# A change to a kernel

A Trainium2 kernel in Tile. Each change is traced through the code before it is run; then its result is given, and at the end why.

## The inputs

From the reference program:

~~~python
D_MODEL = 1024
BATCH = 1
SEQ = 256
DEPTH = 2
SSD_D_INNER = D_MODEL
SSD_HEADDIM = 64
SSD_HEADS = SSD_D_INNER // SSD_HEADDIM
SSD_GROUPS = 2
SSD_HPG = SSD_HEADS // SSD_GROUPS
SSD_STATE = 128
SSD_CONV = 4
SSD_CHUNK = 128
SSD_CONV_DIM = SSD_D_INNER + 2 * SSD_GROUPS * SSD_STATE
RET_HEADS = 4
RET_QK_DIM = 128
RET_HEAD_V = D_MODEL // RET_HEADS
RET_CHUNK = 128
ROPE_BASE = 10000.0
ATT_Q_HEADS = 16
ATT_KV_HEADS = 2
ATT_GROUP = ATT_Q_HEADS // ATT_KV_HEADS
ATT_HEAD_DIM = D_MODEL // ATT_Q_HEADS
WINDOW = 128
ATT_BLOCK = 128
REL_BUCKETS = 32
REL_MAX_EXACT = REL_BUCKETS // 2
REL_MAX_DIST = 128
N_BRANCH = 3
BRANCH_WIDTH = D_MODEL
D_FF = 2816
EPS = 1e-6
NEG = -1e30
IN_WIDTH = sum(IN_SPLIT_SIZES)
kernel_name = "hybrid_ssd_retention_swa_macaron"
~~~

The reference program's inputs, by name, type and shape:

~~~text
x: float32 [1, 256, 1024]
ffn1_pre_g: float32 [2, 1024]
ffn1_post_g: float32 [2, 1024]
w_ffn1_in: float32 [2, 1024, 5632]
w_ffn1_out: float32 [2, 2816, 1024]
mix_pre_g: float32 [2, 1024]
mix_post_g: float32 [2, 1024]
w_in: float32 [2, 1024, 10000]
conv_w: float32 [2, 4, 1536]
conv_b: float32 [2, 1536]
dt_bias: float32 [2, 16]
a_log: float32 [2, 16]
d_skip: float32 [2, 16]
ssd_norm_g: float32 [2, 1024]
ret_gn_g: float32 [2, 1024]
attn_sinks: float32 [2, 16]
rel_bias: float32 [32, 16]
b_gate: float32 [2, 3072]
w_branch: float32 [2, 3, 1024, 1024]
w_out: float32 [2, 1024, 1024]
ffn2_pre_g: float32 [2, 1024]
ffn2_post_g: float32 [2, 1024]
w_ffn2_in: float32 [2, 1024, 5632]
w_ffn2_out: float32 [2, 2816, 1024]
~~~

## The kernel

This version passes the check below. Parts that the changes do not touch are left out, as marked.

~~~python
import math
from contextlib import ExitStack
import numpy as np
import concourse.bass as bass
import concourse.tile as tile
from concourse import mybir
F32 = mybir.dt.float32
R = mybir.dt.float32r
AF = mybir.ActivationFunctionType
ALU = mybir.AluOpType
AX = mybir.AxisListType
P = 128
T = 256
NT = 2
D = 1024
DEPTH = 2
DFF = 2816
EPS = 1e-6
NEG = -1e30
KD = D // P
KF = DFF // P
NFC = DFF // 256
AK0, DT0, AQ0, RQ0, RK0 = 6672, 2560, 5648, 2576, 3088
RV0, RG0, XBC0, Z0, GATE0 = 3600, 4624, 1024, 0, 6928
WIN_COLS = [AQ0, AQ0 + 512, RQ0, RK0, RV0, XBC0, RV0 + 512, XBC0 + 512, RG0, XBC0 + 1024, RG0 + 512,
            GATE0 + 2 * D, GATE0 + 2 * D + 512, Z0, Z0 + 512,
            GATE0 + D, GATE0 + D + 512, GATE0, GATE0 + 512]
N4, N2, N1 = 17, 10, 6
DEBUG = 0
class Trunk:
    def __init__(self, ctx, tc, A, last=None):
        self.tc, self.nc, self.A = tc, tc.nc, A
        pool = lambda name, bufs, **k: ctx.enter_context(tc.tile_pool(name=name, bufs=bufs, **k))
        self.const = pool("const", 1)
        self.big = pool("big", 1)
        self.rawp = pool("raw", 4)
        self.hlp = pool("hl", 8)
        self.gp = pool("gain", 2)
        self.sm = pool("small", 3)
        self.dram = pool("dram", 1, space=bass.MemoryType.DRAM)
        self.acc = pool("acc", 5, space=bass.MemoryType.PSUM)
        self.pst = pool("pst", 3, space=bass.MemoryType.PSUM)
        self.gens = []
    def t4(self, shape, dtype=F32, name="t4"):
        return self.big.tile([P] + shape, dtype, tag="t4", name=name, bufs=N4)
    def t2(self, shape, dtype=F32, name="t2"):
        return self.big.tile([P] + shape, dtype, tag="t2", name=name, bufs=N2)
    def t1(self, shape, dtype=F32, name="t1"):
        return self.big.tile([P] + shape, dtype, tag="t1", name=name, bufs=N1)
    def split(self, hi, lo, src):
        nc = self.nc
        nc.scalar.copy(out=hi, in_=src)
        nc.vector.tensor_tensor(out=lo, in0=src, in1=hi.bitcast(F32), op=ALU.subtract)
    def units(self, w_ap, u, width=512, fine=False):
        nc = self.nc
        out = []
        for h in range(2):
            raw = self.rawp.tile([P, 2, width], F32, tag="raw", name="raw")
            nc.sync.dma_start(out=raw, in_=w_ap[2 * u + h].rearrange("p (k n) -> p k n", k=2))
            hl = self.hlp.tile([P, 2, 2, width], R, tag="hl", name="hl")
            if fine:
                for k in range(2):
                    self.split(hl[:, 0, k], hl[:, 1, k], raw[:, k])
            else:
                self.split(hl[:, 0], hl[:, 1], raw)
            out += [(hl[:, 0, k], hl[:, 1, k]) for k in range(2)]
        return out
    def mm3(self, ps, xh, xl, wh, wl, start, stop):
        mm = self.nc.tensor.matmul
        mm(ps, xh, wl, start=start, stop=False)
        mm(ps, xh, wh, start=False, stop=False)
        mm(ps, xl, wh, start=False, stop=stop)
    def gemm(self, xT, t, slots, width=512):
        ps = self.acc.tile([P, 512], F32, tag="acc", name="acc")
        n = len(slots)
        ts = slice(t * P, t * P + P)
        for k, (wh, wl) in enumerate(slots):
            x = xT[k // 2]
            self.mm3(ps[:, :width], x[:, k % 2, 0, ts], x[:, k % 2, 1, ts], wh, wl, k == 0, k == n - 1)
        return ps
    def gemmT(self, ps, xT, slots, c0):
        for k, (wh, wl) in enumerate(slots):
            x = xT[k // 2]
            cs = slice(c0, c0 + P)
            self.mm3(ps, wh[:, cs], wl[:, cs], x[:, k % 2, 0], x[:, k % 2, 1], k == 0, k == len(slots) - 1)
    def swiglu(self, a, b):
        nc = self.nc
        sl = self.t1([256], name="sl")
        nc.scalar.activation(out=sl, in_=a, func=AF.Silu)
        h = self.t1([256], name="h")
        nc.vector.tensor_tensor(out=h, in0=sl, in1=b, op=ALU.mult)
        return h
    def gain(self, name, l, off=0):
        g = self.gp.tile([P, D], F32, tag="gain", name="gain")
        self.nc.sync.dma_start(out=g, in_=self.A[name][l, off:off + D].partition_broadcast(P))
        return g
    def small(self, n=1, name="s"):
        return self.sm.tile([P, n], F32, tag=f"sm{n}_{name}", name=name)
    def rstd(self, ss, eps):
        nc = self.nc
        v = self.small(1, "v")
        nc.gpsimd.tensor_scalar(out=v, in0=ss[:, 0:1], scalar1=ss[:, 1:2], scalar2=eps, op0=ALU.add, op1=ALU.add)
        r = self.small(1, "r")
        nc.gpsimd.tensor_tensor(out=r, in0=v, in1=self.mhalf, op=ALU.pow)
        return r
    def sumsq(self, parts, scale):
        ss = self.small(2, "ss")
        for i, p in enumerate(parts):
            j = self.big.tile([P, 512], mybir.dt.bfloat16, tag="junk", bufs=1, name="junk")
            self.nc.scalar.activation(out=j, in_=p, func=AF.Square, scale=scale, accum_out=ss[:, i:i + 1])
        return ss
    def transposed(self, dst, src, t):
        nc = self.nc
        ts = slice(t * P, t * P + P)
        n = src.shape[-1] // P
        for q in range(0, n, 4):
            m = min(4, n - q)
            ps = self.pst.tile([P, 4, P], F32, tag="pst", name="pT")
            for j in range(m):
                nc.tensor.transpose(ps[:, j], src[:, (q + j) * P:(q + j + 1) * P], self.ident)
            for j in range(0, m, 2):
                d = dst[(q + j) // 2]
                self.split(d[:, :, 0, ts], d[:, :, 1, ts], ps[:, j:j + 2])
    def new_T(self, n, name):
        return [self.t4([2, 2, T], R, name) for _ in range(n)]
    def prenorm(self, xT, t, g):
        nc = self.nc
        x = self.x
        r = self.rstd(self.sumsq([x[:, t, 0:512], x[:, t, 512:1024]], 1.0 / 32), EPS)
        xn = self.t4([D], name="xn")
        for i in range(2):
            s = slice(512 * i, 512 * i + 512)
            nc.vector.scalar_tensor_tensor(out=xn[:, s], in0=x[:, t, s], scalar=r, in1=g[:, s],
                                           op0=ALU.mult, op1=ALU.mult)
        self.transposed(xT, xn, t)
    def postnorm(self, t, ps, g, scale, eps, out=False):
        nc = self.nc
        x = self.x
        yg = []
        for i in range(2):
            y = self.t2([512], name="yg")
            nc.vector.tensor_tensor(out=y, in0=ps[i], in1=g[:, 512 * i:512 * i + 512], op=ALU.mult)
            yg.append(y)
        r = self.rstd(self.sumsq(ps, scale / 32), eps)
        for i in range(2):
            s = slice(512 * i, 512 * i + 512)
            nc.vector.scalar_tensor_tensor(out=x[:, t, s], in0=yg[i], scalar=r, in1=x[:, t, s],
                                           op0=ALU.mult, op1=ALU.add)
            if out:
                nc.sync.dma_start(out=self.A["out"][0, t * P:t * P + P, s], in_=x[:, t, s])
    def pump(self):
        for g in list(self.gens):
            if next(g, "done") == "done":
                self.gens.remove(g)
    def finish(self, g):
        n = 0
        for r in g:
            assert r != "wait"
            n += 1
        if DEBUG:
            print("finish", n)
        if g in self.gens:
            self.gens.remove(g)
    def copy(self, out, in_):
        self.flip = not getattr(self, "flip", False)
        if self.flip:
            self.nc.scalar.copy(out=out, in_=in_)
        else:
            self.nc.vector.tensor_copy(out=out, in_=in_)
    def pbank(self, dtype=F32):
        return self.pst.tile([P, 4, P], dtype, tag="pst", name="pb")
    def setup(self):
        nc, A = self.nc, self.A
        self.ready = False
        self.first = None
        self.x = self.const.tile([P, NT, D], F32, name="x")
        self.load_x(0)
        self.mhalf = self.const.tile([P, 1], F32, name="mhalf")
        nc.gpsimd.memset(self.mhalf, -0.5)
        self.identr = self.const.tile([P, P], R, name="identr")
        ng = self.t1([P], name="ng")
        nc.sync.dma_start(out=ng, in_=A["c_ident"])
        nc.vector.tensor_copy(out=self.identr, in_=ng)
        self.ident = self.identr.bitcast(F32)
    def load_x(self, t):
        for i in range(2):
            s = slice(512 * i, 512 * i + 512)
            self.nc.sync.dma_start(out=self.x[:, t, s], in_=self.A["x"][0, t * P:t * P + P, s])
    def tables(self):
        nc, A = self.nc, self.A
        self.ready = True
        ld = lambda n, shape: self.const_load(n, shape)
        self.triur = self.const.tile([P, P], R, name="triur")
        ng = self.t1([P], name="ng")
        nc.sync.dma_start(out=ng, in_=A["c_triu"])
        nc.vector.tensor_copy(out=self.triur, in_=ng)
        self.triu = self.triur.bitcast(F32)
        self.ones = self.const.tile([P, 1], F32, name="ones")
        nc.gpsimd.memset(self.ones, 1.0)
        self.dmat = ld("c_dmat", [4, P])
        self.xi = ld("c_xi", [4, P])
        self.zeta = ld("c_zeta", [4])
        self.rope = ld("c_rope", [NT, 3, 64])
        self.revr = self.const.tile([P, P], R, name="revr")
        ng = self.t1([P], name="ng")
        nc.sync.dma_start(out=ng, in_=A["c_rev"])
        nc.vector.tensor_copy(out=self.revr, in_=ng)
        self.acs = [self.dram.tile([NT, 16, P], F32, name=f"acs{l}") for l in range(DEPTH)]
        oh = self.t4([384], name="oh")
        nc.sync.dma_start(out=oh[:32], in_=A["c_onehot"])
        rb = self.small(16, "rb")
        nc.sync.dma_start(out=rb[:32], in_=A["rel_bias"])
        nr = self.t4([384], name="nr")
        nc.sync.dma_start(out=nr[:16], in_=A["c_negrow"])
        ps = self.pst.tile([P, 512], F32, tag="pst", name="pb")
        nc.tensor.matmul(ps[:16, :384], rb[:32], oh[:32], start=True, stop=True)
        rows = self.t4([384], name="rows")
        nc.vector.tensor_tensor(out=rows[:16], in0=ps[:16, :384], in1=nr[:16], op=ALU.add)
        self.rows = self.dram.tile([16, 384], F32, name="rows")
        nc.sync.dma_start(out=self.rows, in_=rows[:16])
    def const_load(self, n, shape):
        t = self.const.tile([P] + shape, F32, name=n)
        self.nc.sync.dma_start(out=t, in_=self.A[n])
        return t
    def begin(self, gname, l):
        g = self.gain(gname, l)
        xT = self.new_T(4, "xT")
        return xT, lambda t: self.prenorm(xT, t, g)
    def ffn_out_slots(self, i, l):
        return sum((self.units(self.A[f"w_ffn{i}_out"][l], u, fine=u > 8) for u in range(11)), [])
    def close(self, order, gemm, gpost, scale, nxt):
        y = {}
        for n, t in order:
            y[t, n] = gemm(n, t)
            if n:
                self.postnorm(t, [y[t, 0], y[t, 1]], gpost, scale, 4 * EPS, nxt is None)
                if nxt:
                    nxt(t)
    def ffn(self, i, l, xT, nxt):
        nc, A = self.nc, self.A
        w = A[f"w_ffn{i}_in"][l]
        hT, slots = [], {}
        order = [(0, 0), (1, 0), (0, 1), (1, 1)] + [(c, t) for c in range(2, NFC) for t in range(NT)]
        for c, t in order:
            if c not in slots:
                slots[c] = self.units(w, 2 * c, fine=c < 2) + self.units(w, 2 * c + 1, fine=c < 2)
                hT += self.new_T(1, "hT")
            if self.first and c == 1:
                self.first = self.first() and None
            if c < 2:
                ps = self.gemm(xT, t, slots[c])
                h = self.swiglu(ps[:, 0:256], ps[:, 256:512])
                self.transposed(hT[c:c + 1], h, t)
            else:
                ps = self.acc.tile([P, 2, T], F32, tag="acc", name="acc")
                for j in range(2):
                    self.gemmT(ps[:, j], xT, slots[c], 256 * j + P * t)
                h = self.swiglu(ps[:, 0], ps[:, 1])
                self.split(hT[c][:, t, 0], hT[c][:, t, 1], h)
            if (c, t) == (2, 1) and not self.ready:
                self.tables()
        gpost = self.gain(f"ffn{i}_post_g", l)
        slots = self.ffn_out_slots(i, l)
        nxT, nx = nxt() if nxt else (None, None)
        self.close([(0, 0), (0, 1), (1, 0), (1, 1)],
                   lambda n, t: self.gemm(hT, t, slots[n * KF:n * KF + KF]), gpost, 2.0, nx)
        return nxT
    def bias_tile(self, h0):
        b = self.t4([4, 256], name="bias")
        src = bass.AP(self.rows.tensor, self.rows.offset + 384 * h0, [[1, P], [384, 4], [1, 256]])
        self.nc.sync.dma_start(out=b, in_=src)
        return b
    def att_kv(self, t, ps):
        nc, S = self.nc, self.S
        if t == 0:
            S["kT"] = self.t4([2, 2, T], R, "kT")
            S["av"] = self.t1([NT, P], name="av")
        k3 = ps[:, 0:P].rearrange("p (g d) -> p g d", g=2)
        kh = self.t1([2, 2, 64], R, name="kh")
        kl = self.t1([2, 2, 64], R, name="kl")
        for o in range(2):
            nc.scalar.copy(out=kh[:, :, o], in_=k3)
            nc.vector.tensor_tensor(out=kl[:, :, o], in0=k3, in1=kh[:, :, o].bitcast(F32), op=ALU.subtract)
        vn = self.t1([P], name="vn")
        nc.scalar.copy(out=vn, in_=ps[:, P:2 * P])
        pT = self.pbank()
        for g in range(2):
            for i, k in enumerate((kh, kl)):
                nc.tensor.matmul(pT[:, 2 * g + i], k[:, g].rearrange("p o d -> p (o d)"), self.revr,
                                 start=True, stop=True)
        self.copy(S["kT"][:, :, :, P - t * P:T - t * P], pT.rearrange("p (g o) n -> p g o n", g=2))
        pv = self.pbank()
        nc.tensor.matmul(pv[:, 0], self.revr.bitcast(F32), vn, start=True, stop=True)
        self.copy(S["av"][:, 1 - t], pv[:, 0])
    def att_q(self, g, t, ps):
        nc, S = self.nc, self.S
        ps = ps.rearrange("p (h d) -> p h d", h=8)
        qn = self.t4([8, 2, 64], R, "qn")
        nc.scalar.activation(out=qn[:, :, 0], in_=ps, func=AF.Copy, scale=0.125)
        nc.vector.scalar_tensor_tensor(out=qn[:, :, 1], in0=ps, scalar=0.125, in1=qn[:, :, 0].bitcast(F32),
                                       op0=ALU.mult, op1=ALU.subtract)
        q = self.t4([8, P], R, "qT")
        for h in range(0, 8, 4):
            pT = self.pbank(R)
            for j in range(4):
                nc.tensor.transpose(pT[:, j], qn[:, h + j].rearrange("p o d -> p (o d)"), self.identr)
            self.copy(q[:, h:h + 4], pT.bitcast(F32))
        S[f"aq{g}{t}"] = q
    def att(self, g):
        nc, S = self.nc, self.S
# ... lines 311 to 317 left out
        for hb in range(0, 8, 4):
            h0 = 8 * g + hb
            bias = self.bias_tile(h0)
            for t in range(NT):
# ... lines 322 to 326 left out
                for j in range(0, 4, 2):
                    pS = self.pst.tile([P, 2, 256], F32, tag="pst", name="pS")
# ... lines 329 to 362 left out
                po = self.pst.tile([P, 2, P], F32, tag="pst", name="po")
# ... lines 364 to 371 left out
    def rotate(self, key, t, ps):
        nc, S = self.nc, self.S
        ps = ps.rearrange("p (h o d) -> p h o d", h=4, o=2)
        a = self.t2([4, 2, 64], name="ra")
        b = self.t2([4, 2, 64], name="rb")
        cs = self.rope[:, t]
        nc.vector.tensor_tensor(out=a, in0=ps, in1=cs[:, 0].unsqueeze(1).unsqueeze(1).to_broadcast([P, 4, 2, 64]),
                                op=ALU.mult)
        for o in range(2):
            nc.vector.tensor_tensor(out=b[:, :, o], in0=ps[:, :, 1 - o],
                                    in1=cs[:, 1 + o].unsqueeze(1).to_broadcast([P, 4, 64]), op=ALU.mult)
        nc.vector.tensor_tensor(out=a, in0=a, in1=b, op=ALU.add)
        a = a.rearrange("p h o d -> p h (o d)")
        pT = self.pbank()
        for h in range(4):
            nc.tensor.transpose(pT[:, h], a[:, h], self.ident)
        q = S[f"{key}{t}"] = self.t2([4, P], name=key)
        self.copy(q, pT)
        if key == "rq" and t == 1:
            S["qx"] = self.t2([4, P], name="qx")
            nc.vector.tensor_tensor(out=S["qx"], in0=q, in1=self.xi, op=ALU.mult)
        if key == "rk" and t == 0:
            S["kz"] = self.t2([4, P], name="kz")
            nc.vector.tensor_tensor(out=S["kz"], in0=a, in1=self.zeta.unsqueeze(2).to_broadcast([P, 4, P]),
                                    op=ALU.mult)
    def ret(self):
        nc, S = self.nc, self.S
# ... lines 399 to 415 left out
        for h in range(0, 4, 2):
            pk = self.pst.tile([P, 2, 256], F32, tag="pst", name="pk")
# ... lines 418 to 422 left out
        for t in range(NT):
            y = self.t4([D], name="yret")
            for n in range(2):
# ... lines 426 to 428 left out
                po = self.pst.tile([P, 2, 256], F32, tag="pst", name="po")
# ... lines 430 to 446 left out
                for i in range(2):
                    h = 2 * n + i
                    tmp = self.t1([256], name="rt")
                    nc.vector.scalar_tensor_tensor(out=tmp, in0=po[:, i], scalar=mv[:, 2 * i:2 * i + 1],
                                                   in1=g[:, 256 * i:256 * i + 256], op0=ALU.subtract, op1=ALU.mult)
                    nc.scalar.activation(out=y[:, 256 * h:256 * h + 256], in_=tmp, func=AF.Copy,
                                         scale=r2[:, i:i + 1])
                yield
            S[f"y1{t}"] = y
    def silu2(self, ps, dtype=F32, name="gz"):
        nc = self.nc
        g = self.t2([512], name=name)
        nc.scalar.activation(out=g, in_=ps, func=AF.Tanh, scale=0.5)
        nc.vector.scalar_tensor_tensor(out=g, in0=g, scalar=1.0, in1=ps, op0=ALU.add, op1=ALU.mult)
        return g
    def decays(self, l, t, g):
        L = self.t4([8, P], name="L")
        a = self.acs[l]
        src = bass.AP(a.tensor, a.offset + (16 * t + 8 * g) * P, [[0, P], [1, 8 * P]])
        self.nc.sync.dma_start(out=L.rearrange("p h n -> p (h n)"), in_=src)
        return L
    def ssd_dt(self, l):
        nc, S = self.nc, self.S
        x = S["dt"]
        sm = lambda n: self.sm.tile([P, NT, 16], F32, tag="dt_" + n, bufs=1, name=n)
# ... lines 472 to 489 left out
        pa = self.pst.tile([P, NT, P], F32, tag="pst", name="pa")
# ... lines 491 to 495 left out
        pc = self.pst.tile([P, 512], F32, tag="pst", name="pc")
# ... lines 497 to 503 left out
        nc.vector.tensor_tensor(out=dx, in0=pc[:, 32:48], in1=nacs[:, 0], op=ALU.add)
        nc.scalar.activation(out=dx, in_=dx, func=AF.Exp)
        return dt, nacs, eo, dx
    def conv(self, i, ps):
        nc, S = self.nc, self.S
        for j in range(2):
            b = 2 * i + j
            if b % 4 == 0:
                c4 = self.t4([4, T], name="xc")
                S.setdefault("blk", []).extend(c4[:, n] for n in range(4))
            p = ps[:, j]
            w = self.cw[:, b]
            a = self.t1([T], name="ca")
            nc.scalar.activation(out=a, in_=p, func=AF.Identity, bias=w[:, 4:5], scale=w[:, 3:4])
            for d in (1, 2, 3):
                nc.vector.scalar_tensor_tensor(out=a[:, d:], in0=p[:, :T - d], scalar=w[:, 3 - d:4 - d],
                                               in1=a[:, d:], op0=ALU.mult, op1=ALU.add)
            th = self.t1([T], name="th")
            nc.scalar.activation(out=th, in_=a, func=AF.Tanh)
            nc.vector.scalar_tensor_tensor(out=S["blk"][b], in0=th, scalar=1.0, in1=a, op0=ALU.add, op1=ALU.mult)
        S[f"xbc{i}"] = True
    def ssd(self, l):
        nc, S = self.nc, self.S
# ... lines 527 to 535 left out
        for t in range(NT):
            for q in range(2):
                pp = self.pst.tile([P, 8, 64], F32, tag="pst", name="px")
# ... lines 539 to 547 left out
        B, C = blk[8:10], blk[10:12]
# ... lines 549 to 564 left out
        prev = self.t4([2, 512], name="prev")
        for g in range(2):
            ps = self.pst.tile([P, 512], F32, tag="pst", name="pp")
# ... lines 568 to 572 left out
        for t in range(NT):
            y = xsd[t].rearrange("p h d -> p (h d)")
            for g in range(2):
                L = nL
# ... lines 577 to 588 left out
                py = self.pst.tile([P, 8, 64], F32, tag="pst", name="py")
# ... lines 590 to 593 left out
                if t:
                    po = self.pst.tile([P, 8, 64], F32, tag="pst", name="po")
# ... lines 596 to 598 left out
                    nc.vector.tensor_tensor(out=tmp, in0=po,
                                            in1=eo[:, 8 * g:8 * g + 8].unsqueeze(2).to_broadcast([P, 8, 64]),
                                            op=ALU.mult)
                    nc.vector.tensor_tensor(out=ys, in0=ys, in1=tmp, op=ALU.add)
                while f"z{g}{t}" not in S:
                    yield "wait"
                ys = y[:, 512 * g:512 * g + 512]
                nc.vector.tensor_tensor(out=ys, in0=ys, in1=S.pop(f"z{g}{t}"), op=ALU.mult)
                yield
            r = self.rstd(self.sumsq([y[:, 0:512], y[:, 512:1024]], 1.0 / 32), 4 * EPS)
            for i in range(2):
                s = slice(512 * i, 512 * i + 512)
                nc.vector.scalar_tensor_tensor(out=y[:, s], in0=y[:, s], scalar=r, in1=self.gssd[:, s],
                                               op0=ALU.mult, op1=ALU.mult)
            S[f"y0{t}"] = y
            yield
    def mixer_consts(self, l):
        nc, A = self.nc, self.A
        c = lambda n, w: self.sm.tile([P] + w, F32, tag="mc_" + n, bufs=1, name=n)
        bc = lambda ap: ap.partition_broadcast(P)
        self.sink, self.ea, self.dsk, self.dtb = (c(n, [16]) for n in ("sink", "ea", "dsk", "dtb"))
        for t, n in ((self.sink, "attn_sinks"), (self.ea, "a_log"), (self.dsk, "d_skip"), (self.dtb, "dt_bias")):
            nc.sync.dma_start(out=t, in_=bc(A[n][l]))
        nc.scalar.activation(out=self.ea, in_=self.ea, func=AF.Exp)
        self.cw = c("cw", [12, 5])
        nc.sync.dma_start(out=self.cw, in_=A["w_conv"][l])
        nc.vector.tensor_scalar(out=self.cw, in0=self.cw, scalar1=0.5, scalar2=None, op0=ALU.mult)
    def mix(self, l, xT, nxt):
        nc, A = self.nc, self.A
        self.mixer_consts(l)
        gret = self.gain("ret_gn_g", l)
        self.gssd = self.gain("ssd_norm_g", l)
        S = self.S = {}
        att, ret, ssd = [self.att(g) for g in range(2)], [self.ret()], [self.ssd(l)]
        self.gens = att + ret + ssd
        W = lambda i: self.units(A["w_main"][l], 2 * i) + self.units(A["w_main"][l], 2 * i + 1)
        dtx = self.sm.tile([P, NT, 16], F32, tag="dt_x", bufs=1, name="dtx")
        skv = self.units(A["w_kvdt"][l], 0, 272) + self.units(A["w_kvdt"][l], 1, 272)
        def kvdt(t):
            ps = self.gemm(xT, t, skv, 272)
            nc.vector.tensor_tensor(out=dtx[:, t], in0=ps[:, 256:272], in1=self.dtb, op=ALU.add)
            self.att_kv(t, ps)
        def main(key, t, slots):
            ps = self.gemm(xT, t, slots)
            n = int(key[2]) if len(key) > 2 else 0
            if key[:2] == "aq":
                self.att_q(n, t, ps)
            elif key[:2] == "rv":
                if n == 0:
                    S[f"rv{t}"] = self.t4([D], name="rv")
                self.copy(S[f"rv{t}"][:, 512 * n:512 * n + 512], ps)
                S[f"rv{n}{t}"] = True
            elif key[:2] == "rg":
                g = self.silu2(ps)
                nc.vector.tensor_tensor(out=g, in0=g, in1=gret[:, 512 * n:512 * n + 512], op=ALU.mult)
                S[f"rg{n}{t}"] = g
            elif key[0] == "z":
                S[f"z{key[1]}{t}"] = self.silu2(ps)
            else:
                self.rotate(key, t, ps)
            self.pump()
        kvdt(0)
        s0 = W(0)
        main("aq0", 0, s0)
        kvdt(1)
        S["dt"] = dtx
        main("aq0", 1, s0)
        ci = 1
        for key in ("aq1", "rq", "rk", "rv0", "xbc0", "rv1", "xbc1", "rg0", "xbc2", "rg1"):
            slots = W(ci)
            ci += 1
            if key[0] == "x":
                c = int(key[3])
                for b in range(2):
                    ps = self.acc.tile([P, 2, T], F32, tag="acc", name="xbc")
# ... lines 674 to 680 left out
        acc = [self.t4([D], name="ysum") for t in range(NT)]
        ysT = self.new_T(4, "ysT")
        for m, gens in ((2, att), (1, ret), (0, ssd)):
# ... lines 684 to 691 left out
            for n in range(2):
                slots = W(ci)
                ci += 1
                for t in range(NT):
                    ps = self.gemm(xT, t, slots)
                    g = gate[n, t] = self.t2([512], name="gate")
                    nc.vector.tensor_tensor(out=g, in0=ps, in1=bg[:, 512 * n:512 * n + 512], op=ALU.add)
                    nc.scalar.activation(out=g, in_=g, func=AF.Tanh, scale=0.5)
                    self.pump()
                if n == 0:
# ... lines 702 to 711 left out
            for n, t in order:
# ... lines 713 to 722 left out
                self.pump()
        gpost = self.gain("mix_post_g", l)
        slots = sum((self.units(A["w_out"][l], u, fine=u > 1) for u in range(4)), [])
        nxT, nx = nxt() if nxt else (None, None)
        self.close([(0, 0), (1, 0), (0, 1), (1, 1)],
                   lambda n, t: self.gemm(ysT, t, slots[8 * n:8 * n + 8]), gpost, 1.0, nx)
        return nxT
def trunk(ctx, tc, A, stop=99):
    k = Trunk(ctx, tc, A)
    k.setup()
    xT, nx = k.begin("ffn1_pre_g", 0)
    nx(0)
    k.first = lambda: (k.load_x(1), nx(1))
    phases = []
    for l in range(DEPTH):
        phases += [(lambda l=l, **a: k.ffn(1, l, **a), "ffn1_pre_g", l), (lambda l=l, **a: k.mix(l, **a), "mix_pre_g", l),
                   (lambda l=l, **a: k.ffn(2, l, **a), "ffn2_pre_g", l)]
    phases = phases[:stop]
    for n, (f, _, _) in enumerate(phases):
        nxt = None
        if n + 1 < len(phases):
            nxt = lambda n=n: k.begin(*phases[n + 1][1:])
        xT = f(xT=xT, nxt=nxt)
def host(inputs):
    f = {n: np.asarray(v) for n, v in inputs.items()}
    out = {}
    def pack(w, width):
        return np.ascontiguousarray(w.reshape(DEPTH, -1, 2, P, width).transpose(0, 1, 3, 2, 4)).reshape(
            DEPTH, -1, P, 2 * width)
# ... lines 752 to 760 left out
    out["w_branch"] = pack(w, 512)
    w = f.pop("w_out").reshape(DEPTH, D, 2, 512).transpose(0, 2, 1, 3)
    out["w_out"] = pack(w, 512)
    cw = np.concatenate([f.pop("conv_w"), f.pop("conv_b")[:, None]], 1)
    out["w_conv"] = np.ascontiguousarray(cw.reshape(DEPTH, 5, 12, P).transpose(0, 3, 2, 1))
    out.update(f)
    out.update(consts())
    out["c_ident"] = np.eye(P, dtype=np.float32)
    return out
def consts():
    f = np.float32
    c = {}
    i = np.arange(P)
    c["c_triu"] = (i[:, None] <= i[None, :]).astype(f)
    c["c_rev"] = np.ascontiguousarray(np.eye(P, dtype=f)[::-1])
    lg = np.log(f(1) - np.exp2(f(-5) - np.arange(4, dtype=f))).astype(f)
    idx = i.astype(f)
    diff = idx[None, :] - idx[:, None]
    dm = np.where(diff[:, None] >= 0, np.exp(np.maximum(diff, 0)[:, None] * lg[None, :, None]), 0)
    c["c_dmat"] = np.ascontiguousarray((dm * f(P ** -0.5)).astype(f))
    xi = np.exp((idx + 1)[None, :] * lg[:, None]).astype(f)
    c["c_xi"] = np.ascontiguousarray(np.broadcast_to(xi, (P, 4, P)))
    c["c_zeta"] = np.exp((f(127) - idx)[:, None] * lg[None, :]).astype(f) * f(P ** -0.5)
    inv = (f(1) / (f(10000) ** (np.arange(0, P, 2, dtype=f) / f(P)))).astype(f)
    ang = np.arange(T, dtype=f)[:, None] * inv[None, :]
    cos, sin = np.cos(ang).astype(f), np.sin(ang).astype(f)
    c["c_rope"] = np.ascontiguousarray(np.stack([cos, -sin, sin], 1).reshape(NT, P, 3, 64).transpose(1, 0, 2, 3))
    oh, nr = np.zeros((32, 384), f), np.zeros((16, 384), f)
    for m in range(384):
        dist = m - 127
        if not 0 <= dist < P:
            nr[:, m] = NEG
        d = max(dist, 0)
        if d < 16:
            b = d
        else:
            b = 16 + int(np.int32(np.log(f(d) / f(16)).astype(f) / f(math.log(128 / 16)) * f(16)))
        oh[min(b, 31), m] = 1
    c["c_onehot"], c["c_negrow"] = oh, nr
    return c
def kernel(**inputs):
    import concourse.bacc as bacc
    from concourse.bass_utils import run_bass_kernel_spmd
    arrays = host(inputs)
    nc = bacc.Bacc("TRN2", target_bir_lowering=False, num_devices=1)
    A = {n: nc.dram_tensor(n, a.shape, mybir.dt.from_np(a.dtype), kind="ExternalInput").ap()
         for n, a in arrays.items()}
    A["out"] = nc.dram_tensor("out", (1, T, D), F32, kind="ExternalOutput").ap()
    with tile.TileContext(nc, schedule_with_timeline_sim=True) as tc:
        with ExitStack() as ctx:
            trunk(ctx, tc, A)
    return run_bass_kernel_spmd(nc, [arrays], core_ids=[0]).results[0]["out"]
~~~

## The check

Each version is built for the chip and then run in the instruction-level simulator with its race detector on. The run must end, and the outputs must be finite and agree with the reference within bounds. A version can fail by a data race, a semaphore race, a deadlock, NaN or inf, wrong values, a read of memory that it has not written, or a refusal by the build. The simulator fills memory that was never written with NaN and refuses most reads of bytes that still belong to an earlier tile. Tile gives a tile its slot at its first write; tiles of one tag take their slots in the order in which the code first writes them, while other ready work may be reordered; a deadlock over slots is found when the kernel is built.

## Change 1, to the kernel above

~~~diff
--- before.py
+++ after.py
@@ -26,6 +26,7 @@
             GATE0 + 2 * D, GATE0 + 2 * D + 512, Z0, Z0 + 512,
             GATE0 + D, GATE0 + D + 512, GATE0, GATE0 + 512]
 N4, N2, N1 = 17, 10, 6
+WARM = 10
 DEBUG = 0
 class Trunk:
     def __init__(self, ctx, tc, A, last=None):
@@ -33,7 +34,7 @@
         pool = lambda name, bufs, **k: ctx.enter_context(tc.tile_pool(name=name, bufs=bufs, **k))
         self.const = pool("const", 1)
         self.big = pool("big", 1)
-        self.rawp = pool("raw", 4)
+        self.rawp = pool("raw", 5)
         self.hlp = pool("hl", 8)
         self.gp = pool("gain", 2)
         self.sm = pool("small", 3)
@@ -67,28 +68,38 @@
         return out
     def mm3(self, ps, xh, xl, wh, wl, start, stop):
         mm = self.nc.tensor.matmul
-        mm(ps, xh, wl, start=start, stop=False)
-        mm(ps, xh, wh, start=False, stop=False)
-        mm(ps, xl, wh, start=False, stop=stop)
-    def gemm(self, xT, t, slots, width=512):
+        return (mm(ps, xh, wl, start=start, stop=False), mm(ps, xh, wh, start=False, stop=False),
+                mm(ps, xl, wh, start=False, stop=stop))
+    def after(self, ins, prev):
+        self.tc.add_manual_dep(ins.ins, prev.ins.name, mybir.DependencyInfo(
+            mybir.DependencyClass.NoSync, mybir.DependencyReason.DATA), reason="order")
+    def gemm(self, xT, t, slots, width=512, at=None, do=None):
         ps = self.acc.tile([P, 512], F32, tag="acc", name="acc")
         n = len(slots)
         ts = slice(t * P, t * P + P)
+        mid = []
         for k, (wh, wl) in enumerate(slots):
             x = xT[k // 2]
-            self.mm3(ps[:, :width], x[:, k % 2, 0, ts], x[:, k % 2, 1, ts], wh, wl, k == 0, k == n - 1)
+            if do and k == at:
+                mid = do()
+                for i in mid:
+                    self.after(i, m[2])
+            m = self.mm3(ps[:, :width], x[:, k % 2, 0, ts], x[:, k % 2, 1, ts], wh, wl, k == 0, k == n - 1)
+            for i in mid:
+                self.after(m[0], i)
+            mid = []
         return ps
     def gemmT(self, ps, xT, slots, c0):
         for k, (wh, wl) in enumerate(slots):
             x = xT[k // 2]
             cs = slice(c0, c0 + P)
             self.mm3(ps, wh[:, cs], wl[:, cs], x[:, k % 2, 0], x[:, k % 2, 1], k == 0, k == len(slots) - 1)
-    def swiglu(self, a, b):
+    def swiglu(self, a, b, r):
         nc = self.nc
         sl = self.t1([256], name="sl")
-        nc.scalar.activation(out=sl, in_=a, func=AF.Silu)
+        self.last_silu = nc.scalar.activation(out=sl, in_=a, func=AF.Silu, scale=r)
         h = self.t1([256], name="h")
-        nc.vector.tensor_tensor(out=h, in0=sl, in1=b, op=ALU.mult)
+        nc.vector.scalar_tensor_tensor(out=h, in0=b, scalar=r, in1=sl, op0=ALU.mult, op1=ALU.mult)
         return h
     def gain(self, name, l, off=0):
         g = self.gp.tile([P, D], F32, tag="gain", name="gain")
@@ -96,11 +107,11 @@
         return g
     def small(self, n=1, name="s"):
         return self.sm.tile([P, n], F32, tag=f"sm{n}_{name}", name=name)
-    def rstd(self, ss, eps):
+    def rstd(self, ss, eps, r=None):
         nc = self.nc
         v = self.small(1, "v")
         nc.gpsimd.tensor_scalar(out=v, in0=ss[:, 0:1], scalar1=ss[:, 1:2], scalar2=eps, op0=ALU.add, op1=ALU.add)
-        r = self.small(1, "r")
+        r = self.small(1, "r") if r is None else r
         nc.gpsimd.tensor_tensor(out=r, in0=v, in1=self.mhalf, op=ALU.pow)
         return r
     def sumsq(self, parts, scale):
@@ -123,25 +134,35 @@
                 self.split(d[:, :, 0, ts], d[:, :, 1, ts], ps[:, j:j + 2])
     def new_T(self, n, name):
         return [self.t4([2, 2, T], R, name) for _ in range(n)]
-    def prenorm(self, xT, t, g):
+    def prenorm(self, xT, t, g, r):
         nc = self.nc
         x = self.x
-        r = self.rstd(self.sumsq([x[:, t, 0:512], x[:, t, 512:1024]], 1.0 / 32), EPS)
-        xn = self.t4([D], name="xn")
-        for i in range(2):
-            s = slice(512 * i, 512 * i + 512)
-            nc.vector.scalar_tensor_tensor(out=xn[:, s], in0=x[:, t, s], scalar=r, in1=g[:, s],
-                                           op0=ALU.mult, op1=ALU.mult)
-        self.transposed(xT, xn, t)
-    def postnorm(self, t, ps, g, scale, eps, out=False):
+        ts = slice(t * P, t * P + P)
+        made = []
+        for q in range(0, KD, 4):
+            ps = self.pst.tile([P, 4, P], F32, tag="pst", name="pT")
+            for j in range(4):
+                made.append(nc.tensor.transpose(ps[:, j], x[:, t, (q + j) * P:(q + j + 1) * P], self.ident))
+            for j in range(4):
+                k = q + j
+                hi, lo = xT[k // 2][:, k % 2, 0, ts], xT[k // 2][:, k % 2, 1, ts]
+                last = nc.scalar.activation(out=hi, in_=ps[:, j], func=AF.Copy, scale=g[:, k:k + 1])
+                nc.vector.scalar_tensor_tensor(out=lo, in0=ps[:, j], scalar=g[:, k:k + 1], in1=hi.bitcast(F32),
+                                               op0=ALU.mult, op1=ALU.subtract)
+        with self.tc.issue_after(last.ins):
+            ss = self.sumsq([x[:, t, 0:512], x[:, t, 512:1024]], 1.0 / 32)
+        self.rstd(ss, EPS, r)
+        return made
+    def posthalf(self, i, ps, g, scale, ss):
+        y = self.t2([512], name="yg")
+        j = self.big.tile([P, 512], mybir.dt.bfloat16, tag="junk", bufs=1, name="junk")
+        self.nc.scalar.activation(out=j, in_=ps, func=AF.Square, scale=scale / 32, accum_out=ss[:, i:i + 1])
+        self.nc.vector.tensor_tensor(out=y, in0=ps, in1=g[:, 512 * i:512 * i + 512], op=ALU.mult)
+        return y
+    def postnorm(self, t, yg, ss, eps, out=False):
         nc = self.nc
         x = self.x
-        yg = []
-        for i in range(2):
-            y = self.t2([512], name="yg")
-            nc.vector.tensor_tensor(out=y, in0=ps[i], in1=g[:, 512 * i:512 * i + 512], op=ALU.mult)
-            yg.append(y)
-        r = self.rstd(self.sumsq(ps, scale / 32), eps)
+        r = self.rstd(ss, eps)
         for i in range(2):
             s = slice(512 * i, 512 * i + 512)
             nc.vector.scalar_tensor_tensor(out=x[:, t, s], in0=yg[i], scalar=r, in1=x[:, t, s],
@@ -171,15 +192,20 @@
         return self.pst.tile([P, 4, P], dtype, tag="pst", name="pb")
     def setup(self):
         nc, A = self.nc, self.A
-        self.ready = False
-        self.first = None
+        self.first = True
         self.x = self.const.tile([P, NT, D], F32, name="x")
         self.load_x(0)
         self.mhalf = self.const.tile([P, 1], F32, name="mhalf")
         nc.gpsimd.memset(self.mhalf, -0.5)
         self.identr = self.const.tile([P, P], R, name="identr")
         ng = self.t1([P], name="ng")
-        nc.sync.dma_start(out=ng, in_=A["c_ident"])
+        nc.scalar.dma_start(out=ng, in_=A["c_ident"])
+        warm = self.t2([512], R, "warm")
+        nc.vector.memset(warm.bitcast(F32), 0.0)
+        ps = self.acc.tile([P, 512], F32, tag="acc", name="acc")
+        for i in range(WARM):
+            nc.tensor.matmul(ps, warm[:, 0:P], warm, start=i == 0, stop=i == WARM - 1)
+        nc.scalar.activation(out=self.small(1, "w"), in_=self.mhalf, func=AF.Silu)
         nc.vector.tensor_copy(out=self.identr, in_=ng)
         self.ident = self.identr.bitcast(F32)
     def load_x(self, t):
@@ -188,7 +214,6 @@
             self.nc.sync.dma_start(out=self.x[:, t, s], in_=self.A["x"][0, t * P:t * P + P, s])
     def tables(self):
         nc, A = self.nc, self.A
-        self.ready = True
         ld = lambda n, shape: self.const_load(n, shape)
         self.triur = self.const.tile([P, P], R, name="triur")
         ng = self.t1([P], name="ng")
@@ -222,48 +247,49 @@
         t = self.const.tile([P] + shape, F32, name=n)
         self.nc.sync.dma_start(out=t, in_=self.A[n])
         return t
-    def begin(self, gname, l):
-        g = self.gain(gname, l)
+    def begin(self, gname, l, queue=None):
+        g = self.sm.tile([P, KD], F32, tag="pg", name="pg", bufs=2)
+        (queue or self.nc.sync).dma_start(out=g, in_=self.A[gname][l])
         xT = self.new_T(4, "xT")
-        return xT, lambda t: self.prenorm(xT, t, g)
+        r = [self.sm.tile([P, 1], F32, tag=f"pr{t}", name="pr", bufs=2) for t in range(NT)]
+        return (xT, r), lambda t: self.prenorm(xT, t, g, r[t])
     def ffn_out_slots(self, i, l):
         return sum((self.units(self.A[f"w_ffn{i}_out"][l], u, fine=u > 8) for u in range(11)), [])
-    def close(self, order, gemm, gpost, scale, nxt):
-        y = {}
+    def close(self, order, gemm, at, gpost, scale, nxt):
+        yg, ss = {}, [self.small(2, "ss") for t in range(NT)]
         for n, t in order:
-            y[t, n] = gemm(n, t)
+            last = (n, t) == (1, 1) and nxt
+            ps = gemm(n, t, at if last else None, (lambda: nxt(0)) if last else None)
+            yg[t, n] = self.posthalf(n, ps, gpost, scale, ss[t])
             if n:
-                self.postnorm(t, [y[t, 0], y[t, 1]], gpost, scale, 4 * EPS, nxt is None)
-                if nxt:
-                    nxt(t)
+                self.postnorm(t, [yg[t, 0], yg[t, 1]], ss[t], 4 * EPS, nxt is None)
+        self.second = (lambda: nxt(1)) if nxt else None
     def ffn(self, i, l, xT, nxt):
         nc, A = self.nc, self.A
+        xT, r = xT
         w = A[f"w_ffn{i}_in"][l]
         hT, slots = [], {}
         order = [(0, 0), (1, 0), (0, 1), (1, 1)] + [(c, t) for c in range(2, NFC) for t in range(NT)]
+        at, where = 2, (1, 0)
+        if self.first:
+            order[1:3] = [(0, 1), (1, 0)]
+            at, where = 5, (0, 0)
         for c, t in order:
             if c not in slots:
                 slots[c] = self.units(w, 2 * c, fine=c < 2) + self.units(w, 2 * c + 1, fine=c < 2)
                 hT += self.new_T(1, "hT")
-            if self.first and c == 1:
-                self.first = self.first() and None
-            if c < 2:
-                ps = self.gemm(xT, t, slots[c])
-                h = self.swiglu(ps[:, 0:256], ps[:, 256:512])
-                self.transposed(hT[c:c + 1], h, t)
-            else:
-                ps = self.acc.tile([P, 2, T], F32, tag="acc", name="acc")
-                for j in range(2):
-                    self.gemmT(ps[:, j], xT, slots[c], 256 * j + P * t)
-                h = self.swiglu(ps[:, 0], ps[:, 1])
-                self.split(hT[c][:, t, 0], hT[c][:, t, 1], h)
-            if (c, t) == (2, 1) and not self.ready:
+            ps = self.gemm(xT, t, slots[c], 512, at, self.second if (c, t) == where else None)
+            h = self.swiglu(ps[:, 0:256], ps[:, 256:512], r[t])
+            self.transposed(hT[c:c + 1], h, t)
+            if (c, t) == (2, 1) and self.first:
+                self.first = None
                 self.tables()
         gpost = self.gain(f"ffn{i}_post_g", l)
         slots = self.ffn_out_slots(i, l)
         nxT, nx = nxt() if nxt else (None, None)
         self.close([(0, 0), (0, 1), (1, 0), (1, 1)],
-                   lambda n, t: self.gemm(hT, t, slots[n * KF:n * KF + KF]), gpost, 2.0, nx)
+                   lambda n, t, at, do: self.gemm(hT, t, slots[n * KF:n * KF + KF], 512, at, do),
+                   KF - 4, gpost, 2.0, nx)
         return nxT
     def bias_tile(self, h0):
         b = self.t4([4, 256], name="bias")
@@ -278,11 +304,13 @@
         k3 = ps[:, 0:P].rearrange("p (g d) -> p g d", g=2)
         kh = self.t1([2, 2, 64], R, name="kh")
         kl = self.t1([2, 2, 64], R, name="kl")
+        r = S["r"][t]
         for o in range(2):
-            nc.scalar.copy(out=kh[:, :, o], in_=k3)
-            nc.vector.tensor_tensor(out=kl[:, :, o], in0=k3, in1=kh[:, :, o].bitcast(F32), op=ALU.subtract)
+            nc.scalar.activation(out=kh[:, :, o], in_=k3, func=AF.Copy, scale=r)
+            nc.vector.scalar_tensor_tensor(out=kl[:, :, o], in0=k3, scalar=r, in1=kh[:, :, o].bitcast(F32),
+                                           op0=ALU.mult, op1=ALU.subtract)
         vn = self.t1([P], name="vn")
-        nc.scalar.copy(out=vn, in_=ps[:, P:2 * P])
+        nc.scalar.activation(out=vn, in_=ps[:, P:2 * P], func=AF.Copy, scale=r)
         pT = self.pbank()
         for g in range(2):
             for i, k in enumerate((kh, kl)):
@@ -296,8 +324,9 @@
         nc, S = self.nc, self.S
         ps = ps.rearrange("p (h d) -> p h d", h=8)
         qn = self.t4([8, 2, 64], R, "qn")
-        nc.scalar.activation(out=qn[:, :, 0], in_=ps, func=AF.Copy, scale=0.125)
-        nc.vector.scalar_tensor_tensor(out=qn[:, :, 1], in0=ps, scalar=0.125, in1=qn[:, :, 0].bitcast(F32),
+        r = S["r8"][t]
+        nc.scalar.activation(out=qn[:, :, 0], in_=ps, func=AF.Copy, scale=r)
+        nc.vector.scalar_tensor_tensor(out=qn[:, :, 1], in0=ps, scalar=r, in1=qn[:, :, 0].bitcast(F32),
                                        op0=ALU.mult, op1=ALU.subtract)
         q = self.t4([8, P], R, "qT")
         for h in range(0, 8, 4):
@@ -375,11 +404,15 @@
         a = self.t2([4, 2, 64], name="ra")
         b = self.t2([4, 2, 64], name="rb")
         cs = self.rope[:, t]
-        nc.vector.tensor_tensor(out=a, in0=ps, in1=cs[:, 0].unsqueeze(1).unsqueeze(1).to_broadcast([P, 4, 2, 64]),
-                                op=ALU.mult)
+        r = S["r"][t]
+        nc.vector.scalar_tensor_tensor(out=a.rearrange("p h o d -> p (h o) d"),
+                                       in0=ps.rearrange("p h o d -> p (h o) d"), scalar=r,
+                                       in1=cs[:, 0].unsqueeze(1).to_broadcast([P, 8, 64]),
+                                       op0=ALU.mult, op1=ALU.mult)
         for o in range(2):
-            nc.vector.tensor_tensor(out=b[:, :, o], in0=ps[:, :, 1 - o],
-                                    in1=cs[:, 1 + o].unsqueeze(1).to_broadcast([P, 4, 64]), op=ALU.mult)
+            nc.vector.scalar_tensor_tensor(out=b[:, :, o], in0=ps[:, :, 1 - o], scalar=r,
+                                           in1=cs[:, 1 + o].unsqueeze(1).to_broadcast([P, 4, 64]),
+                                           op0=ALU.mult, op1=ALU.mult)
         nc.vector.tensor_tensor(out=a, in0=a, in1=b, op=ALU.add)
         a = a.rearrange("p h o d -> p h (o d)")
         pT = self.pbank()
@@ -453,10 +486,10 @@
                                          scale=r2[:, i:i + 1])
                 yield
             S[f"y1{t}"] = y
-    def silu2(self, ps, dtype=F32, name="gz"):
+    def silu2(self, ps, rh, name="gz"):
         nc = self.nc
         g = self.t2([512], name=name)
-        nc.scalar.activation(out=g, in_=ps, func=AF.Tanh, scale=0.5)
+        nc.scalar.activation(out=g, in_=ps, func=AF.Tanh, scale=rh)
         nc.vector.scalar_tensor_tensor(out=g, in0=g, scalar=1.0, in1=ps, op0=ALU.add, op1=ALU.mult)
         return g
     def decays(self, l, t, g):
@@ -506,12 +539,14 @@
         return dt, nacs, eo, dx
     def conv(self, i, ps):
         nc, S = self.nc, self.S
+        pr = self.t2([2, T], name="pr")
+        nc.vector.tensor_tensor(out=pr, in0=ps, in1=S["rT"].unsqueeze(1).to_broadcast([P, 2, T]), op=ALU.mult)
         for j in range(2):
             b = 2 * i + j
             if b % 4 == 0:
                 c4 = self.t4([4, T], name="xc")
                 S.setdefault("blk", []).extend(c4[:, n] for n in range(4))
-            p = ps[:, j]
+            p = pr[:, j]
             w = self.cw[:, b]
             a = self.t1([T], name="ca")
             nc.scalar.activation(out=a, in_=p, func=AF.Identity, bias=w[:, 4:5], scale=w[:, 3:4])
@@ -603,7 +638,8 @@
                 while f"z{g}{t}" not in S:
                     yield "wait"
                 ys = y[:, 512 * g:512 * g + 512]
-                nc.vector.tensor_tensor(out=ys, in0=ys, in1=S.pop(f"z{g}{t}"), op=ALU.mult)
+                nc.vector.scalar_tensor_tensor(out=ys, in0=S.pop(f"z{g}{t}"), scalar=S["r"][t], in1=ys,
+                                               op0=ALU.mult, op1=ALU.mult)
                 yield
             r = self.rstd(self.sumsq([y[:, 0:512], y[:, 512:1024]], 1.0 / 32), 4 * EPS)
             for i in range(2):
@@ -619,7 +655,7 @@
         self.sink, self.ea, self.dsk, self.dtb = (c(n, [16]) for n in ("sink", "ea", "dsk", "dtb"))
         for t, n in ((self.sink, "attn_sinks"), (self.ea, "a_log"), (self.dsk, "d_skip"), (self.dtb, "dt_bias")):
             nc.sync.dma_start(out=t, in_=bc(A[n][l]))
-        nc.scalar.activation(out=self.ea, in_=self.ea, func=AF.Exp)
+        self.after(nc.scalar.activation(out=self.ea, in_=self.ea, func=AF.Exp), self.last_silu)
         self.cw = c("cw", [12, 5])
         nc.sync.dma_start(out=self.cw, in_=A["w_conv"][l])
         nc.vector.tensor_scalar(out=self.cw, in0=self.cw, scalar1=0.5, scalar2=None, op0=ALU.mult)
@@ -628,7 +664,14 @@
         self.mixer_consts(l)
         gret = self.gain("ret_gn_g", l)
         self.gssd = self.gain("ssd_norm_g", l)
-        S = self.S = {}
+        xT, r = xT
+        S = self.S = {"r": r}
+        r8, rh = ([self.small(1, f"{n}{t}") for t in range(NT)] for n in ("r8", "rh"))
+        def scales(t):
+            for o, c in ((r8, 0.125), (rh, 0.5)):
+                nc.gpsimd.tensor_scalar(out=o[t], in0=r[t], scalar1=c, scalar2=None, op0=ALU.mult)
+        scales(0)
+        S["r8"] = r8
         att, ret, ssd = [self.att(g) for g in range(2)], [self.ret()], [self.ssd(l)]
         self.gens = att + ret + ssd
         W = lambda i: self.units(A["w_main"][l], 2 * i) + self.units(A["w_main"][l], 2 * i + 1)
@@ -636,32 +679,44 @@
         skv = self.units(A["w_kvdt"][l], 0, 272) + self.units(A["w_kvdt"][l], 1, 272)
         def kvdt(t):
             ps = self.gemm(xT, t, skv, 272)
-            nc.vector.tensor_tensor(out=dtx[:, t], in0=ps[:, 256:272], in1=self.dtb, op=ALU.add)
+            nc.vector.scalar_tensor_tensor(out=dtx[:, t], in0=ps[:, 256:272], scalar=r[t], in1=self.dtb,
+                                           op0=ALU.mult, op1=ALU.add)
             self.att_kv(t, ps)
-        def main(key, t, slots):
-            ps = self.gemm(xT, t, slots)
+        def main(key, t, slots, at=None, do=None):
+            ps = self.gemm(xT, t, slots, 512, at, do)
             n = int(key[2]) if len(key) > 2 else 0
             if key[:2] == "aq":
                 self.att_q(n, t, ps)
             elif key[:2] == "rv":
                 if n == 0:
                     S[f"rv{t}"] = self.t4([D], name="rv")
-                self.copy(S[f"rv{t}"][:, 512 * n:512 * n + 512], ps)
+                o = S[f"rv{t}"][:, 512 * n:512 * n + 512]
+                if n:
+                    nc.scalar.activation(out=o, in_=ps, func=AF.Copy, scale=r[t])
+                else:
+                    nc.vector.tensor_scalar(out=o, in0=ps, scalar1=r[t], scalar2=None, op0=ALU.mult)
                 S[f"rv{n}{t}"] = True
             elif key[:2] == "rg":
-                g = self.silu2(ps)
-                nc.vector.tensor_tensor(out=g, in0=g, in1=gret[:, 512 * n:512 * n + 512], op=ALU.mult)
+                g = self.silu2(ps, rh[t])
+                nc.vector.scalar_tensor_tensor(out=g, in0=g, scalar=r[t], in1=gret[:, 512 * n:512 * n + 512],
+                                               op0=ALU.mult, op1=ALU.mult)
                 S[f"rg{n}{t}"] = g
             elif key[0] == "z":
-                S[f"z{key[1]}{t}"] = self.silu2(ps)
+                S[f"z{key[1]}{t}"] = self.silu2(ps, rh[t])
             else:
                 self.rotate(key, t, ps)
             self.pump()
         kvdt(0)
         s0 = W(0)
-        main("aq0", 0, s0)
+        main("aq0", 0, s0, 5, self.second)
+        scales(1)
         kvdt(1)
         S["dt"] = dtx
+        pr = self.pbank()
+        for t in range(NT):
+            nc.tensor.transpose(pr[:, t], r[t].to_broadcast([P, P]), self.ident)
+        S["rT"] = self.sm.tile([P, T], F32, tag="rT", bufs=1, name="rT")
+        self.copy(S["rT"], pr[:, 0:2].rearrange("p t n -> p (t n)"))
         main("aq0", 1, s0)
         ci = 1
         for key in ("aq1", "rq", "rk", "rv0", "xbc0", "rv1", "xbc1", "rg0", "xbc2", "rg1"):
@@ -695,7 +750,8 @@
                 for t in range(NT):
                     ps = self.gemm(xT, t, slots)
                     g = gate[n, t] = self.t2([512], name="gate")
-                    nc.vector.tensor_tensor(out=g, in0=ps, in1=bg[:, 512 * n:512 * n + 512], op=ALU.add)
+                    nc.vector.scalar_tensor_tensor(out=g, in0=ps, scalar=r[t], in1=bg[:, 512 * n:512 * n + 512],
+                                                   op0=ALU.mult, op1=ALU.add)
                     nc.scalar.activation(out=g, in_=g, func=AF.Tanh, scale=0.5)
                     self.pump()
                 if n == 0:
@@ -725,14 +781,18 @@
         slots = sum((self.units(A["w_out"][l], u, fine=u > 1) for u in range(4)), [])
         nxT, nx = nxt() if nxt else (None, None)
         self.close([(0, 0), (1, 0), (0, 1), (1, 1)],
-                   lambda n, t: self.gemm(ysT, t, slots[8 * n:8 * n + 8]), gpost, 1.0, nx)
+                   lambda n, t, at, do: self.gemm(ysT, t, slots[8 * n:8 * n + 8], 512, at, do),
+                   3, gpost, 1.0, nx)
         return nxT
 def trunk(ctx, tc, A, stop=99):
     k = Trunk(ctx, tc, A)
     k.setup()
-    xT, nx = k.begin("ffn1_pre_g", 0)
+    xT, nx = k.begin("ffn1_pre_g", 0, tc.nc.scalar)
     nx(0)
-    k.first = lambda: (k.load_x(1), nx(1))
+    def second():
+        k.load_x(1)
+        return nx(1)
+    k.second = second
     phases = []
     for l in range(DEPTH):
         phases += [(lambda l=l, **a: k.ffn(1, l, **a), "ffn1_pre_g", l), (lambda l=l, **a: k.mix(l, **a), "mix_pre_g", l),
@@ -763,6 +823,8 @@
     out["w_out"] = pack(w, 512)
     cw = np.concatenate([f.pop("conv_w"), f.pop("conv_b")[:, None]], 1)
     out["w_conv"] = np.ascontiguousarray(cw.reshape(DEPTH, 5, 12, P).transpose(0, 3, 2, 1))
+    for n in ("ffn1_pre_g", "mix_pre_g", "ffn2_pre_g"):
+        out[n] = np.ascontiguousarray(f.pop(n).reshape(DEPTH, KD, P).transpose(0, 2, 1))
     out.update(f)
     out.update(consts())
     out["c_ident"] = np.eye(P, dtype=np.float32)
~~~

### Trace

**Step 1. Hunks in order.**
- `WARM = 10`; `raw` pool 4 to 5.
- `mm3` returns its matmuls; `after` adds a NoSync edge; `gemm` gains `at`/`do`.
- `swiglu` takes `r`; `rstd` takes an output tile.
- `prenorm` transposes raw `x` through two `pst` banks, applies the gain per partition, and writes `r`.
- `posthalf`/`postnorm` split the closing norm.
- `setup`: ident DMA on the ACT queue, `warm` (t2, R), 10 matmuls into `acc`, a Silu into `sm1_w`.
- `begin`: tags `pg`, `pr0`, `pr1`, each with bufs=2.
- `close`: `nxt(0)` inside the last gemm, `self.second` deferred.
- `ffn`: new order, and `gemmT` dropped for c >= 2.
- Attention, rotate, silu2, conv, ssd, dt and gates take `r`, `r8`, `rh` or `rT`.
- `host` reshapes three gains.

**Step 2. Is normalising after the product still the same function?**
xT now holds x·g and each consumer must supply r.
- FFN: Silu(r·a), then (b·r)·sl.
- k, v, q (`r8` = r/8), dt, rotate and rv each multiply once.
- rg: `(tanh(rh*ps)+1)*ps`, then `scalar=r[t]` with gret.
- z: the same, with `S["r"][t]` in ssd.
- Gates: ps·r + bg.
- xbc has tokens on the free axis. `pr = ps * rT` comes before all four taps, and both the activation and the shifted reads take `p = pr[:, j]`.

No printed consumer lacks its factor.

**Step 3. rT.**
`r[t].to_broadcast([P, P])` has in[j,i] = r[j], so the transpose gives out[i,j] = r[j]. Banks `pr[:, 0]` and `pr[:, 1]` give 256 columns, matching `[P, T]`. It is written after `kvdt(1)` and before the key loop that calls conv. r[1] comes from `self.second` in `main("aq0", 0, ...)`, earlier still.

**Step 4. Gain layout.**
Host gives [l,p,k] = g[128k+p], shape (2,128,8). `pg` is [P,8], and `g[:, k:k+1]` meets transposed block k, whose partition p is feature 128k+p. The layouts agree.

**Step 5. FFN layout for c >= 2.**
The old gemmT used columns 256j+128t: j selects a or b, t the feature block. The new gemm gives a in 0:256 and b in 256:512. `transposed` then puts feature block j at `hT[c][:, j, 0, ts]`, the old position. Both token halves are written, t=0 and t=1.

**Step 6. Can the new edges form a cycle?**
First FFN: the gemm for (0,0) has 8 slots and `at`=5. The eight transposes follow m[2] of k=4 and precede m[0] of k=5. They need x[:,1] from `load_x(1)` and `pst` slots, and neither needs k=5.

Middle phase: (1,0) at k=2. The earlier `pst` tile in code order is hT[0]'s for (0,0), which needs only the finished gemm and r[0], written by the previous close.

Mix: aq0 at k=5, with kvdt(0) before it.

Close: FFN k=18 of 22, mix k=3 of 8. x[:,0] needs postnorm(0), traced before gemm (1,1) in both orders: `[(0,0),(0,1),(1,0),(1,1)]` and `[(0,0),(1,0),(0,1),(1,1)]`.

In every case `m` exists when `do` fires. No edge points backwards. In the close of the last FFN `nxt` is None, so `do` is None there.

**Step 7. The `junk` slot (bufs=1) and `ss` (bufs=3).**
In the last close gemm the Square of prenorm(0) is first written before posthalf(1,1). It waits for the last gain copy on ACT, which does not need gemm (1,1) to end. The next one waits for ss[0], read by postnorm(0). No circle here.

**Step 8. r and pg lifetimes.**
At a close the current pr0 and the next pr0 occupy two slots; the slot reused belongs to two phases back. pr1 for the next phase is written in that phase. The `pg` captured by `self.second` is the current phase's, and the following `begin` takes the other slot.

**Step 9. t4 and t2 pressure.**
- FFN holds 4 xT + 11 hT = 15 of 17. The next xT takes the two slots left and two of the old xT's slots, free after the last input gemm. The xn tile is gone.
- t2 gains `pr` in conv. At xbc2: rq0, rq1, qx, rk0, rk1, kz, rg00 and rg01 are at most 8, plus pr = 9 of 10. The following rg1 brought the old kernel to 10 if nothing is freed. Hidden lines of ret may hold others; nothing printed shows a shortage.
- `pr` is 2·256·4 = 2048 B, the t2 size.

**Step 10. Does the extra raw tile fit?**
- t4 69632, t2 20480, t1 6144, raw 5·4096 = 20480, hl 65536, gain 8192, junk 1024: 191488 B.
- const: x 8192, identr/triur/revr 1536, dmat and xi 4096, rope 1536, three padded smalls 96: 15456 B.
- Sum 206944 against about 208 KiB, leaving about 5,900.
- Printed smalls: v, r, ss 288; rb 192; mixer 512; dtx 128; new pg 64, pr 128, rT 1024, r8/rh 384, w 96: 2816.

That leaves about 3,100 B for hidden small tags, each 96 or 128 B if similar to those shown. It is tight, but some 25 such tags would fit. The omitted lines prevent a final total.

**Step 11. Operands.**
Every scalar_tensor_tensor has at most one PSUM tensor: swiglu b, rotate ps, gate ps, dt ps, and `lo` with ps. GpSimd sees only `r` tiles in SBUF. ACT Copy with a pointer scale is an ordinary affine scale. The t2 slot for `warm` is 2048 B; its output is one bank, never read, with `start` on i=0.

**Step 12. `warm`.**
All 512 columns are zeroed before the matmuls, so nothing unwritten is read. Could the build object that a float32r matmul reads bytes written through `warm.bitcast(F32)`? All other printed R matmul operands are written as R. Zero is the same in both formats, but the Trainium skill does not say whether a builder check looks at the writer's dtype. This remains a residual risk of a refusal.

**Step 13. Partial xT and the Exp edge.**
gemm for t=0 reads only `ts` 0:128 while nx(1) writes 128:256. xbc reads all 256 columns only after the second half. `last_silu` belongs to the FFN just before each mix, so the Exp edge points to an earlier ACT instruction.

**Step 14. Weighing.**
No certain fault was found. The riskiest new access is the t=1 half of xT and r[1], written in the middle of another gemm. `scales(1)` and `kvdt(1)` after `main("aq0", 0, s0, 5, self.second)` close it in mix, and `where`, (0,0) in the first FFN and (1,0) in the later ones, before (0,1) closes it in ffn. What remains is refusal over the R dtype of `warm` or over space, then t2 pressure. The forecast is a pass.

Verdict before the run: it passes the check (chance of passing: 73 in 100).

### Result

The version passed the check.

## Why change 1 passed

A near version read memory that it had not written, or went out of bounds:

~~~text
RuntimeError: Attempt to read data for sbuf tensor pr_1337 (id: 234) accessed memory that's uninitialized
~~~

From that version to this one:

~~~diff
--- before.py
+++ after.py
@@ -668,7 +668,8 @@
         S = self.S = {"r": r}
         r8, rh = ([self.small(1, f"{n}{t}") for t in range(NT)] for n in ("r8", "rh"))
-        for t in range(NT):
+        def scales(t):
             for o, c in ((r8, 0.125), (rh, 0.5)):
                 nc.gpsimd.tensor_scalar(out=o[t], in0=r[t], scalar1=c, scalar2=None, op0=ALU.mult)
+        scales(0)
         S["r8"] = r8
         att, ret, ssd = [self.att(g) for g in range(2)], [self.ret()], [self.ssd(l)]
@@ -709,4 +710,5 @@
         s0 = W(0)
         main("aq0", 0, s0, 5, self.second)
+        scales(1)
         kvdt(1)
         S["dt"] = dtx
~~~

The change splits prenorm in time: `nxt(0)` fills `r[0]` at the previous close, but `self.second`, that is `nxt(1)`, fills `r[1]` through `self.rstd(ss, EPS, r)` only inside the gemm of `main("aq0", 0, s0, 5, self.second)`. Anything in `mix` that reads `r[1]` must therefore be traced after that line.

The printed version does this. `scales(0)` runs early, because `att_q` for t=0 needs `r8[0]`. `scales(1)` stands directly after the `main` call and ahead of `kvdt(1)` and `main("aq0", 1, s0)`.

The near version had `for t in range(NT):` at the top of `mix`, so at t=1 the GpSimd `tensor_scalar` read `in0=r[t]` before any write of that tile was traced. Its message names `pr_1337`, and `r` is created with `name="pr"`. `conv` also names a t2 tile `pr`, but that one is written by a `tensor_tensor` just before its reads, and the differing lines touch only the `r` reads, so the message very likely names `r[1]`.

The deciding rule comes from the code's trace order and from the check's treatment of unwritten memory: Tile orders a read after writes already traced, and cannot attach it to one traced later.

On a chip. No chip run of this version is shown, and a pass in the simulator leaves that open.

The trace in hindsight. The forecast was right. Step 14 decided it: it named `r[1]`, written in the middle of another gemm, as the riskiest access and cited `scales(1)` after `main`.

Step 3 is false in "Banks `pr[:, 0]` and `pr[:, 1]`": `pbank` is one tile of 4·128·4 = 2048 B, so both are slices of one bank. Step 11 is false in "GpSimd sees only `r` tiles": `rstd` also gives it `ss`, `v` and `mhalf`, all in SBUF.

The byte sums of step 10 recount correctly. The pass settles its fit, the t2 pressure of step 9 and, for this build, the `warm` dtype doubt of step 12. Steps 9 and 10 rested partly on left-out lines.

To carry over. When a change moves one token half's producer into a callback fired inside a later gemm, list every read of that half's scale, small derived copies included, and check that each is traced after the call that fires it.
